# A change to a kernel

A Trainium2 kernel in raw Bass. Each change is traced through the code before it is run; then its result is given, and at the end why.

## The inputs

From the reference program:

~~~python
D_MODEL = 1024
BATCH = 1
SEQ = 1024
DEPTH = 1
CHUNK = 64
HEAD_DIM = 64
SWA_Q_HEADS = 8
SWA_KV_HEADS = 2
SWA_GROUP = SWA_Q_HEADS // SWA_KV_HEADS
SWA_WIDTH = SWA_Q_HEADS * HEAD_DIM
SWA_KV_WIDTH = SWA_KV_HEADS * HEAD_DIM
SWA_WINDOW = 128
SWA_WINDOW_CHUNKS = SWA_WINDOW // CHUNK
SB_HEADS = 8
SB_WIDTH = SB_HEADS * HEAD_DIM
SB_BLOCK = 128
ROPE_THETA = 10000.0
LN_EPS = 1e-5
DEEPNORM_ALPHA = (2.0 * DEPTH) ** 0.25
DEEPNORM_BETA = (8.0 * DEPTH) ** -0.25
COL_SIZES = (SWA_WIDTH, SWA_KV_WIDTH, SWA_KV_WIDTH, SWA_WIDTH,
             SB_WIDTH, SB_WIDTH, SB_WIDTH, SB_WIDTH,
             D_MODEL, D_MODEL)
IN_WIDTH = sum(COL_SIZES)
kernel_name = "hybrid_swa_sink_stickbreaking_gated_deepnorm"
_drawn_inputs = setup_inputs
def setup_inputs(seed: int = 0) -> dict:
    key = jax.random.key(seed)
    ks = jax.random.split(key, 9)
    f32 = jnp.float32
    x = jax.random.normal(ks[0], (BATCH, SEQ, D_MODEL), f32)
    w_in = jax.random.normal(ks[1], (DEPTH, D_MODEL, IN_WIDTH), f32) * D_MODEL ** -0.5
    b_in = 0.02 * jax.random.normal(ks[2], (DEPTH, IN_WIDTH), f32)
    sinks = 0.5 * jax.random.normal(ks[3], (DEPTH, SWA_Q_HEADS), f32)
    w_up_a = jax.random.normal(ks[4], (DEPTH, SWA_WIDTH, D_MODEL), f32) * (SWA_WIDTH ** -0.5) * DEEPNORM_BETA
    w_up_b = jax.random.normal(ks[5], (DEPTH, SB_WIDTH, D_MODEL), f32) * (SB_WIDTH ** -0.5) * DEEPNORM_BETA
    w_out = jax.random.normal(ks[6], (DEPTH, D_MODEL, D_MODEL), f32) * (D_MODEL ** -0.5) * DEEPNORM_BETA
    ln_g = 1.0 + 0.02 * jax.random.normal(ks[7], (DEPTH, D_MODEL), f32)
    ln_b = 0.02 * jax.random.normal(ks[8], (DEPTH, D_MODEL), f32)
    return {"x": x, "w_in": w_in, "b_in": b_in, "sinks": sinks, "w_up_a": w_up_a,
            "w_up_b": w_up_b, "w_out": w_out, "ln_g": ln_g, "ln_b": ln_b}
def setup_inputs(seed=0):
    import zlib
    import numpy as np
    out = dict(_drawn_inputs(seed))
    spreads = {}
    factors = {'b_in': 8.0, 'sinks': 8.0, 'w_up_a': 4.056, 'ln_g': 2.862, 'ln_b': 2.991}
    for name, (base, spread) in spreads.items():
        noise = np.random.default_rng([zlib.crc32(name.encode()), seed]).standard_normal(out[name].shape)
        drawn = base * np.exp(spread * noise) if base else spread * noise
        out[name] = __import__('jax').numpy.asarray(drawn.astype(out[name].dtype))
    for name, factor in factors.items():
        out[name] = (out[name] * factor).astype(out[name].dtype)
    return out
~~~

## The kernel

This version passes the check below. Parts that the changes do not touch are left out, as marked.

~~~python
from contextlib import ExitStack
import numpy as np
import concourse.bass as bass
from concourse import mybir
F32 = mybir.dt.float32
F32R = mybir.dt.float32r
ACT = mybir.ActivationFunctionType
ALU = mybir.AluOpType
AX_X = mybir.AxisListType.X
P = 128
SEQ = 1024
D = 1024
HD = 64
KT = D // P
SB = SEQ // P
HALF = 512
CHUNK = 64
NCHUNK = SEQ // CHUNK
GROUP = 4
PAIRS = 4
SCALE = HD ** -0.5
ALPHA = 2.0 ** 0.25
LN_EPS = 1e-5
K_A, V_A, Q_A, GATE_A = 0, 1, 2, 6
V_B0, GATE_B0, LOOP_B = 10, 11, 12
MG_0 = LOOP_B + 4 * PAIRS - 2
LOOP_U = MG_0 + 2
W_OUT = MG_0 + 3 * KT
N_TILES = W_OUT + KT
WARM_UP = 16
EARLY = 3
USE_U = MG_0
STEP_COLS = SEQ + P
T_GROUPS = 3
T_PAIR = 2 + 8 * T_GROUPS
def up_tile(j):
    return LOOP_U + 3 * j + 1 if j < KT - 1 else W_OUT - 1
def merge_tile(j, ab):
    return MG_0 + ab if j == 0 else LOOP_U + 3 * (j - 1) + 2 * ab
def out_bank(s, h):
    return (0, 6, 2, 4)[s % 4] + h
def mma3(pe, out, w_hi, w_lo, x_hi, x_lo, first, last):
    pe.matmul(out, w_hi, x_hi, start=first, stop=False)
    pe.matmul(out, w_hi, x_lo, start=False, stop=False)
    return pe.matmul(out, w_lo, x_hi, start=False, stop=last)
def build(nc, xt, xn, w, bias, cos, sin, sinks, ln_g, ln_b, out):
    with ExitStack() as ctx:
        def sb(name, shape, dt=F32, where=ctx):
            return where.enter_context(nc.sbuf_tensor(name, shape, dt))
        def sem(name):
            return ctx.enter_context(nc.semaphore(name))
        x_hi = sb("x_hi", [P, KT, SEQ], F32R)
        x_lo = sb("x_lo", [P, KT, SEQ], F32R)
        raw = sb("raw", [P, 2, D])
        w_hi = sb("w_hi", [P, 2, D], F32R)
        w_lo = sb("w_lo", [P, 2, D], F32R)
        o_t = sb("o_t", [P, KT, SEQ])
        v_t = sb("v_t", [P, SEQ])
# ... lines 59 to 61 left out
        sink_c = sb("sink_c", [P, GROUP])
        nsink_c = sb("nsink_c", [P, GROUP])
        small = sb("small", [P, 8, 8])
        eps_c = sb("eps_c", [P, 1])
        sig_m = sb("sig_m", [P, 6, HALF])
        sig_g = sig_m[:, 2, :]
        o_part = sig_m[:, 3, :]
        cos_t, sin_t = o_t[:, 0, :], o_t[:, 1, :]
        ps = ctx.enter_context(nc.psum_tensor("ps", [P, 8, HALF], F32))
        x_in = [sem(f"x_in{k}") for k in range(2 * KT)]
        raw_in = [sem(f"raw_in{i}") for i in range(2)]
        const_in = sem("const_in")
        first_in, first_hi, first_lo = sem("first_in"), sem("first_hi"), sem("first_lo")
        rope_in = sem("rope_in")
        ln_in = sem("ln_in")
        xn_in = [sem(f"xn_in{i}") for i in range(2)]
        k_dup = sem("k_dup")
        out_done = [sem(f"out_done{i}") for i in range(2)]
        masks = sem("masks")
        eps_set = sem("eps_set")
        ones_set, sink_set, stick_ones = sem("ones_set"), sem("sink_set"), sem("stick_ones")
        x_hi_done, x_lo_done = sem("x_hi_done"), sem("x_lo_done")
        hi_done, lo_first, lo_done = sem("hi_done"), sem("lo_first"), sem("lo_done")
        half_done = sem("half_done")
        bank_free = [sem("bank_free0"), sem("bank_free1")]
# ... lines 87 to 134 left out
        def step(k):
            h, j = k % 2, k // 2
            return h, j, SEQ - P * j, SB - 1 - j, P * (j + 1)
        @block.sync
        def _(sp):
            def load_w(n):
                if n >= 2:
                    if n - 2 <= W_OUT:
                        sp.wait_ge(lo_done, n - 1)
                    else:
                        sp.wait_ge(wo_lo, n - 2 - W_OUT)
                sp.dma_start(raw[:, n % 2, :], w[n]).then_inc(raw_in[n % 2], 16)
            def duplicate_keys(keys):
                for part in range(2):
                    for g in range(2):
                        have, want = slice(HD * g, HD * g + HD), slice(HD - HD * g, P - HD * g)
                        sp.dma_start(keys[want, part, g, :].bitcast(F32),
                                     keys[have, part, g, :].bitcast(F32)).then_inc(k_dup, 16)
            sp.dma_start(raw[:, 0, 0:HALF], w[0][:, 0:HALF]).then_inc(first_in, 16)
            for h in range(2):
                cols = slice(HALF * h, HALF * (h + 1))
                for k in range(KT):
                    if h == 0 and k == 2:
                        sp.dma_start(raw[:, 0, HALF:D], w[0][:, HALF:D]).then_inc(raw_in[0], 16)
                    sp.dma_start(o_t[:, k, cols], xt[k][:, cols]).then_inc(x_in[KT * h + k], 16)
                if h == 0:
                    for dst, src in ((bias_c, bias), (sink_c, sinks)):
                        sp.dma_start(dst[:], src).then_inc(const_in, 16)
                    load_w(1)
            sp.wait_ge(x_lo_done, KT + 2)
            sp.dma_start(cos_t, cos).then_inc(rope_in, 16)
            sp.dma_start(sin_t, sin).then_inc(rope_in, 16)
            load_w(2)
            load_w(3)
            for n in range(4, LOOP_B + 4):
                if n == 5:
                    sp.wait_ge(k_split, 4)
                    duplicate_keys(ka)
                load_w(n)
            for p in range(PAIRS):
                sp.wait_ge(bank_free[0], LOOP_B + 4 * p + 1)
                sp.wait_ge(bank_free[1], LOOP_B + 4 * p + 1)
                duplicate_keys(ks)
                if p < PAIRS - 1:
                    for i in range(4):
                        load_w(LOOP_B + 4 * (p + 1) + i)
            for n in range(LOOP_B + 4 * PAIRS, N_TILES):
                load_w(n)
            sp.wait_ge(m_set, 2 * KT)
            sp.dma_start(g_bc, ln_g).then_inc(ln_in, 16)
            sp.dma_start(b_bc, ln_b).then_inc(ln_in, 16)
            sp.wait_ge(wo_lo, KT - 1)
            def store_rows(s):
                for h in range(2):
                    cols = slice(HALF * h, HALF * (h + 1))
                    if s < SB - 1:
                        sp.wait_ge(ln_out, 2 * s + h + 1)
                    else:
                        sp.wait_ge(ln_last, h + 1)
                    sp.dma_start(out[s][:, cols], o_t[:, 2 + s % 2, cols]).then_inc(out_done[s % 2], 16)
            for s in range(SB):
                if s >= 2:
                    sp.wait_ge(r_set, 2 * (s - 1))
                sp.dma_start(raw[:, s % 2, :], xn[s]).then_inc(xn_in[s % 2], 16)
                if s >= 1:
                    store_rows(s - 1)
            store_rows(SB - 1)
            sp.wait_ge(out_done[0], 32 * (SB // 2))
            sp.wait_ge(out_done[1], 32 * (SB // 2))
        @block.gpsimd
        def _(pool):
# ... lines 206 to 210 left out
            pool.affine_select(out=later[:], in_=later[:], compare_op=ALU.is_gt, fill=0.0, base=0,
                               pattern=[[1, P]], channel_multiplier=-1).then_inc(masks, 1)
            def low_weights(n, parts=None):
                pool.wait_ge(hi_done, n + 1)
                for part in parts or (None,):
                    cols = slice(0, D) if part is None else slice(HALF * part, HALF * (part + 1))
                    pool.tensor_tensor(w_lo[:, n % 2, cols], raw[:, n % 2, cols],
                                       w_hi[:, n % 2, cols].bitcast(F32),
                                       ALU.subtract).then_inc(lo_first if part == 0 else lo_done, 1)
            def gate_product(p, h):
                cols = slice(HALF * h, HALF * (h + 1))
                pool.wait_ge(bank_free[h], GATE_B0 + 4 * p + 1)
                o = o_t[:, 4 + p, cols]
                pool.tensor_tensor(o, o, sig_g[:], ALU.mult).then_inc(gate_set, 1)
            def keeps(p, k, q):
                h, tb, n1, tb2, n2 = step(k)
                i = 8 * p + k
                at, m = ((0, n1), (n1, n2))[q]
                bt = beta[:, i % 2, at:at + m]
                pool.wait_ge((za_free, zb_free)[q], i + 1)
                pool.tensor_tensor(bt[:, 0:P], bt[:, 0:P], later[:], ALU.mult).then_inc(masked, 1)
                pool.wait_ge(masked, 2 * i + q + 1)
                if i >= 2:
                    pool.wait_ge(scanned, 2 * (i - 1))
                pool.tensor_scalar(keep[:, i % 2, at:at + m], bt, -1.0, 1.0, ALU.mult, ALU.add).then_inc(kept, 1)
            def store_out(p, k):
                h, tb, n1, tb2, n2 = step(k)
                i = 8 * p + k
                r = slice(HD * h, HD * h + HD)
                pool.wait_ge(o_free, i + 1)
                both = o_part[r, :].rearrange("p (q s t) -> p q s t", q=2, s=2)
                pool.tensor_tensor(both[:, :, 0, :], both[:, :, 0, :], both[:, :, 1, :],
                                  ALU.add).then_inc(o_summed, 1)
                pool.wait_ge(o_summed, i + 1)
                for q, t in ((0, tb), (1, tb2)):
                    o = o_t[r, 4 + p, P * t:P * (t + 1)]
                    pool.tensor_tensor(o, o, both[:, q, 0, :], ALU.mult).then_inc(o_set, 1)
                pool.wait_ge(o_set, 2 * (i + 1))
            pool.wait_ge(lo_done, 1)
            for n in range(1, LOOP_B + 1):
                low_weights(n)
            for h in range(2):
                gate_product(0, h)
            low_weights(LOOP_B + 1)
            pool.wait_ge(masks, 2)
            for p in range(PAIRS):
                n = LOOP_B + 4 * p
                if p > 0:
                    for k in range(5, 8):
                        store_out(p - 1, k)
                low_weights(n + 2)
                low_weights(n + 3)
                for k in range(8):
                    keeps(p, k, 0)
                    if k in (4, 5):
                        low_weights(n + 4, (k - 4,))
                    if k > 5 and p < PAIRS - 1:
                        gate_product(p + 1, k - 6)
                    keeps(p, k, 1)
                    if k >= 3:
                        pool.wait_ge(kept, 2 * (8 * p + k + 1))
                        if k == 3:
                            pool.wait_ge(gate_set, 2 * (p + 1))
                        if k == 4:
                            pool.wait_ge(lo_first, p + 1)
                        if k == 5:
                            pool.wait_ge(lo_done, n + 5)
                        if k > 5 and p < PAIRS - 1:
                            pool.wait_ge(gate_set, 2 * p + k - 3)
                        store_out(p, k - 3)
                low_weights(n + 5)
                pool.wait_ge(lo_done, n + 6)
            store_out(PAIRS - 1, 5)
            for k in range(EARLY):
                pool.wait_ge(oh_done, k + 1)
                pool.tensor_tensor(r_lo[:, k, :], o_t[:, k, :], r_hi[:, k, :].bitcast(F32),
                                   ALU.subtract).then_inc(oe_done, 1)
                if k == 1:
                    pool.wait_ge(oe_done, k + 1)
# ... lines 290 to 298 left out
                for h in range(2):
                    cols = slice(HALF * h, HALF * (h + 1))
                    y = o_t[:, 2 + s % 2, cols]
                    pool.wait_ge(ln_norm, 2 * s + h + 1)
                    pool.tensor_tensor(y, o_t[:, s % 2, cols], g_bc[:, cols], ALU.mult).then_inc(ln_gain, 1)
                    pool.wait_ge(ln_gain, 2 * s + h + 1)
                    pool.tensor_tensor(y, y, b_bc[:, cols], ALU.add).then_inc(ln_out, 1)
        @block.scalar
        def _(act):
            def tile_used(n):
                j, i = divmod(n - LOOP_U, 3)
                if n < LOOP_U:
                    act.wait_ge(half_done, 2 * n + 2)
                elif i == 1:
                    act.wait_ge(up_done, j + 1)
                else:
                    act.wait_ge(half_done, 2 * (USE_U + 2 * (j + 1) + i // 2) + 2)
            def weight_hi(n):
                act.wait_ge(raw_in[n % 2], 16 * (n // 2 + 1))
                if n >= 2:
                    tile_used(n - 2)
                act.activation(w_hi[:, n % 2, :], raw[:, n % 2, :], ACT.Copy).then_inc(hi_done, 1)
            def half(h):
                return slice(HALF * h, HALF * (h + 1))
            def b_of(n, lo=0, hi=P):
                return bias_c[lo:hi, n:n + 1]
            def rope_index(n, h):
                return 2 * (n if n == K_A else n - 1) + h
            def rope_swap(n, h):
                i = rope_index(n, h)
                act.wait_ge(half_done, 2 * n + h + 1)
                if i >= 2:
                    act.wait_ge(rope_done, i - 1)
                for q in range(4):
                    o = 32 * (q ^ 1)
                    act.activation(sig_m[o:o + 32, i % 2, :], ps[32 * q:32 * q + 32, h, :], ACT.Identity,
                                   bias=b_of(n, 32 * q, 32 * q + 32)).then_inc(swapped, 1)
            def rope_hi(n, h):
                i = rope_index(n, h)
                act.wait_ge(rope_done, i + 1)
                for g in range(2):
                    r = slice(HD * g, HD * g + HD)
                    rot = sig_m[r, 2 + i % 2, :]
                    if n == K_A:
                        dst, src = ka[r, 0, g, half(h)], rot
                    else:
                        dst = qa[r, g, 8 * h:8 * h + 8, n - Q_A, :]
                        src = rot.rearrange("p (c t) -> p c t", t=CHUNK)
                    act.activation(dst, src, ACT.Copy).then_inc(split_hi, 1)
            def head_hi(n, h, dst):
                act.wait_ge(half_done, 2 * n + h + 1)
                for g in range(2):
                    r = slice(HD * g, HD * g + HD)
                    act.activation(dst[r, g, half(h)], ps[r, h, :], ACT.Identity,
                                   bias=b_of(n, HD * g, HD * g + HD)).then_inc(split_hi, 1)
            def value_half(n, h):
                act.wait_ge(half_done, 2 * n + h + 1)
                act.activation(v_t[:, half(h)], ps[:, h, :], ACT.Identity,
                               bias=b_of(n)).then_inc(bank_free[h], 1)
            def gate_b_half(n, h):
                p = (n - GATE_B0) // 4
                act.wait_ge(half_done, 2 * n + h + 1)
                if p == 0:
                    act.wait_ge(ga_set, 1)
                act.activation(o_t[:, 4 + p, half(h)], ps[:, h, :], ACT.Identity, bias=b_of(n))
                if 2 * p + h > 0:
                    act.wait_ge(gate_set, 2 * p + h)
                act.activation(sig_g[:], ps[:, h, :], ACT.Sigmoid, bias=b_of(n)).then_inc(bank_free[h], 1)
            act.wait_ge(first_in, 16)
            act.activation(w_hi[:, 0, 0:HALF], raw[:, 0, 0:HALF], ACT.Copy).then_inc(first_hi, 1)
            for h in range(2):
                for k in range(KT):
                    if h == 0 and k == 2:
                        act.wait_ge(raw_in[0], 16)
                        act.activation(w_hi[:, 0, HALF:D], raw[:, 0, HALF:D], ACT.Copy).then_inc(hi_done, 1)
                    act.wait_ge(x_in[KT * h + k], 16)
                    act.activation(x_hi[:, k, half(h)], o_t[:, k, half(h)], ACT.Copy).then_inc(x_hi_done, 1)
                if h == 0:
                    weight_hi(1)
            act.wait_ge(const_in, 32)
            def window_group(i):
                act.wait_ge(tp_done, i + 1)
                src = ps[:, 5 + i % 2, :]
                full = 4 if i < 3 else 3
                ins = act.activation(v_win[:, 4 * i:4 * i + full, :].rearrange("p a b -> p (a b)"),
                                     src[:, 0:P * full], ACT.Copy)
                if i == 3:
                    ins = act.activation(v_win[0:CHUNK, NCHUNK - 1, :],
                                         src[0:CHUNK, P * 3:P * 4], ACT.Copy)
                ins.then_inc(tp_free, 1)
            before = None
            for n in range(0, GATE_A):
                if n > Q_A:
                    window_group(n - Q_A - 1)
                for h in range(2):
                    if n == V_A:
                        value_half(n, h)
                    else:
                        rope_swap(n, h)
                    if before:
                        rope_hi(*before)
                    before = None if n == V_A else (n, h)
                weight_hi(n + 2)
            rope_hi(*before)
            window_group(3)
            for c in range(NCHUNK + 2):
                if c >= 2:
                    i = c - 2
                    rows = P if i < NCHUNK - 1 else CHUNK
                    act.wait_ge(tp_done, 4 + i + 1)
                    if i >= 2:
                        act.wait_ge(oa_done, i - 1)
                    act.activation(prob_t[0:rows, i % 2, :], ps[0:rows, 5 + i % 2, :],
                                   ACT.Copy).then_inc(tp_free, 1)
                if c < NCHUNK:
                    if c % 2 == 0:
                        n, h = GATE_A + c // 4, (c % 4) // 2
                        act.wait_ge(half_done, 2 * n + h + 1)
                        act.activation(o_t[:, 4 + c // 4, half(h)], ps[:, h, :], ACT.Identity,
                                       bias=b_of(n)).then_inc(bank_free[h], 1)
                    if c % 4 == 3:
                        weight_hi(GATE_A + c // 4 + 2)
# ... lines 421 to 433 left out
            def gate_a_sigmoid(i):
                if i >= 2:
                    act.wait_ge(ga_set, i - 1)
                act.activation(beta[:, i % 2, 0:SEQ], o_t[:, 4 + i, :], ACT.Sigmoid).then_inc(ga_sig, 1)
# ... lines 438 to 444 left out
            def turned_hi(p, k, groups):
                for g in groups:
                    i = T_PAIR * p + 2 + T_GROUPS * k + g
                    nb = 4 if g < 2 else 1
                    act.wait_ge(tb_done, i + 1)
                    act.activation(w_t[:, 4 * g:4 * g + nb, 0, :],
                                   ps[:, 5 + i % 2, 0:P * nb].rearrange("p (a t) -> p a t", t=P),
                                   ACT.Copy).then_inc(tb_hi, 1)
            def values_hi(p):
                for g in range(2):
                    i = T_PAIR * p + g
                    act.wait_ge(tb_done, i + 1)
                    act.activation(v_n[:, 4 * g:4 * g + 4, :, 0, :],
                                   ps[:, 5 + i % 2, :].rearrange("p (a h d) -> p a h d", h=2, d=HD),
                                   ACT.Copy).then_inc(tb_hi, 1)
            def betas(p, k, q):
                h, tb, n1, tb2, n2 = step(k)
                i = 8 * p + k
                act.wait_ge(z_done, i + 1)
                dst = beta[:, i % 2, :]
                if i == 0:
                    act.wait_ge(ga_set, 4)
                if q == 0:
                    act.activation(dst[:, 0:n1], z_big[:, 0:n1], ACT.Sigmoid, scale=SCALE).then_inc(za_free, 1)
                else:
                    act.activation(dst[:, n1:n1 + n2], z_small[:, 0:n2], ACT.Sigmoid,
                                   scale=SCALE).then_inc(zb_free, 1)
            def copy_out(p, k):
                h = k % 2
                i = 8 * p + k
                act.wait_ge(o_done, i + 1)
                if i >= 1:
                    act.wait_ge(o_set, 2 * i)
                act.activation(o_part[HD * h:HD * h + HD, :], ps[HD - HD * h:P - HD * h, 7, :],
                               ACT.Copy).then_inc(o_copied, 1)
            def merge_gate(j, ab, h):
                act.wait_ge(half_done, 2 * (USE_U + 2 * j + ab) + h + 1)
                if ab == 0 and j >= 2:
                    act.wait_ge(m_set, 2 * (j - 2) + h + 1)
                if ab == 1 and j >= 1:
                    act.wait_ge(m_set, 2 * (j - 1) + h + 1)
                act.activation(sig_m[:, 4 * ab + (2 * (j % 2) if ab == 0 else 0) + h, :], ps[:, h, :],
                               ACT.Sigmoid, bias=b_of(merge_tile(j, ab))).then_inc(mg_sig, 1)
# ... lines 488 to 532 left out
            def branch_hi(k):
                act.activation(r_hi[:, k, :], o_t[:, k, :], ACT.Copy).then_inc(oh_done, 1)
            turned_hi(PAIRS - 1, 6, (0, 1))
            copy_out(PAIRS - 1, 5)
# ... lines 537 to 557 left out
            def merged_hi(k):
                act.activation(x_hi[:, k, :], o_t[:, k, :], ACT.Copy).then_inc(mh_done, 1)
            def w_out_hi(k):
                n = W_OUT + k
                act.wait_ge(raw_in[n % 2], 16 * (n // 2 + 1))
                act.activation(r_hi[:, k, :], raw[:, n % 2, :], ACT.Copy).then_inc(wo_hi, 1)
            act.wait_ge(m_set, 2 * (KT - 1))
            merged_hi(0)
# ... lines 566 to 582 left out
        def _(dve):
            def half(h):
                return slice(HALF * h, HALF * (h + 1))
            def b_of(n, lo=0, hi=P):
                return bias_c[lo:hi, n:n + 1]
            def rope_index(n, h):
                return 2 * (n if n == K_A else n - 1) + h
            def rotate(n, h):
# ... lines 591 to 595 left out
                dve.scalar_tensor_tensor(out=t_cos, in0=ps[:, h, :], scalar=b_of(n), in1=cos_t[:, half(h)],
                                         op0=ALU.add, op1=ALU.mult).then_inc(bank_free[h], 1)
                dve.tensor_tensor(t_swap, t_swap, sin_t[:, half(h)], ALU.mult).then_inc(dve_rope, 1)
                dve.wait_ge(bank_free[h], n + 1)
                dve.wait_ge(dve_rope, i + 1)
                if i >= 2:
                    dve.wait_ge(split_hi, 2 * (i - 1))
                dve.tensor_tensor(t_rot, t_cos, t_swap, ALU.add).then_inc(rope_done, 1)
            def rope_lo(n, h):
                i = rope_index(n, h)
                dve.wait_ge(rope_done, i + 1)
                for g in range(2):
# ... lines 608 to 611 left out
                    if n == K_A:
                        dve.tensor_tensor(ka[r, 1, g, half(h)], rot, ka[r, 0, g, half(h)].bitcast(F32),
                                          ALU.subtract).then_inc(k_split, 1)
                    else:
                        dve.tensor_tensor(
                            qa[o, g, 8 * h:8 * h + 8, n - Q_A, :], rot.rearrange("p (c t) -> p c t", t=CHUNK),
                            qa[r, g, 8 * h:8 * h + 8, n - Q_A, :].bitcast(F32),
                            ALU.subtract).then_inc(q_split, 1)
            ROPE_HI = 2 * 2 * 5
            def head_lo(p, n, h, dst, is_key):
                i = ROPE_HI + 8 * p + (0 if is_key else 4) + 2 * h
                dve.wait_ge(split_hi, i + 2)
                for g in range(2):
                    r = slice(HD * g, HD * g + HD)
                    o = slice(HD - HD * g, P - HD * g)
                    if is_key:
                        hi_part, to = dst[r, 0, g, half(h)], dst[r, 1, g, half(h)]
                    else:
                        hi_part, to = dst[r, g, half(h)], dst[o, g, half(h)]
                    ins = dve.scalar_tensor_tensor(out=to, in0=ps[r, h, :], scalar=b_of(n, HD * g, HD * g + HD),
                                                   in1=hi_part.bitcast(F32), op0=ALU.add, op1=ALU.subtract)
                ins.then_inc(bank_free[h], 1)
            dve.memset(eps_c[:], LN_EPS).then_inc(eps_set, 1)
            dve.wait_ge(first_hi, 1)
            dve.tensor_tensor(w_lo[:, 0, 0:HALF], raw[:, 0, 0:HALF], w_hi[:, 0, 0:HALF].bitcast(F32),
                              ALU.subtract).then_inc(first_lo, 1)
            for h in range(2):
                for k in range(KT):
                    if h == 0 and k == 2:
                        dve.wait_ge(hi_done, 1)
                        dve.tensor_tensor(w_lo[:, 0, HALF:D], raw[:, 0, HALF:D],
                                          w_hi[:, 0, HALF:D].bitcast(F32), ALU.subtract).then_inc(lo_done, 1)
                    dve.wait_ge(x_hi_done, KT * h + k + 1)
                    dve.tensor_tensor(x_lo[:, k, half(h)], o_t[:, k, half(h)], x_hi[:, k, half(h)].bitcast(F32),
                                      ALU.subtract).then_inc(x_lo_done, 1)
            dve.wait_ge(const_in, 32)
            dve.tensor_scalar(nsink_c[:], sink_c[:], -1.0, None, ALU.mult).then_inc(sink_set, 1)
            dve.wait_ge(rope_in, 32)
            before = None
            for n in range(0, GATE_A):
                if n != V_A:
                    for h in range(2):
                        rotate(n, h)
                        if before:
                            rope_lo(*before)
                        before = (n, h)
            rope_lo(*before)
            def prob_norm(c):
                keys = P if c < NCHUNK - 1 else CHUNK
                sm = small[:, c % 2 * 3:c % 2 * 3 + 3, :]
                dve.wait_ge(za_exp, 5 * (c + 1))
                dve.tensor_tensor(sm[:, 2, 0:4], sm[:, 2, 0:4], sm[:, 2, 4:8], ALU.add).then_inc(za_sum, 1)
                dve.wait_ge(za_sum, 2 * c + 1)
                dve.reciprocal(sm[:, 2, 0:4], sm[:, 2, 0:4]).then_inc(za_sum, 1)
                dve.wait_ge(za_sum, 2 * c + 2)
                pr = prob[:, c % 3, :].rearrange("p (a k) -> p a k", k=P)[:, :, 0:keys]
                dve.tensor_tensor(pr, pr, sm[:, 2, 0:4].unsqueeze(2).to_broadcast([P, 4, keys]),
                                  ALU.mult).then_inc(za_p, 1)
# ... lines 670 to 691 left out
            def gate_a_product(i):
                dve.wait_ge(ga_sig, i + 1)
                sg = beta[:, i % 2, 0:SEQ]
                dve.tensor_tensor(sg, sg, o_t[:, 4 + i, :], ALU.mult).then_inc(ga_mul, 1)
                dve.wait_ge(ga_mul, i + 1)
                if i == 0:
                    dve.wait_ge(oa_free, NCHUNK)
                dve.tensor_tensor(o_t[:, i, :], o_t[:, i, :], sg, ALU.mult).then_inc(ga_set, 1)
# ... lines 700 to 703 left out
            def parts(k):
                h, tb, n1, tb2, n2 = step(k)
                return (stick_a, 0, n1), (stick_b, n1, n2)
            def scan(p, k, q):
                i = 8 * p + k
                stick, at, m = parts(k)[q]
                kp = keep[:, i % 2, at:at + m]
                dve.wait_ge(kept, 2 * i + q + 1)
                if i > 0:
                    dve.wait_ge(w_ready, 2 * (i - 1) + q + 1)
                dve.tensor_tensor_scan(stick[:, 1:m + 1], kp, kp, 1.0,
                                       ALU.mult, ALU.bypass).then_inc(scanned, 1)
            def break_sticks(p, k):
                i = 8 * p + k
                for q, (stick, at, m) in enumerate(parts(k)):
                    bt = beta[:, i % 2, at:at + m]
                    dve.wait_ge(scanned, 2 * i + q + 1)
                    dve.tensor_tensor(bt, bt, stick[:, 0:m], ALU.mult).then_inc(w_ready, 1)
            def turned_lo(p, k, groups):
                for g in groups:
                    i = T_PAIR * p + 2 + T_GROUPS * k + g
                    nb = 4 if g < 2 else 1
                    dve.wait_ge(tb_hi, i + 1)
                    dve.tensor_tensor(w_t[:, 4 * g:4 * g + nb, 1, :],
                                      ps[:, 5 + i % 2, 0:P * nb].rearrange("p (a t) -> p a t", t=P),
                                      w_t[:, 4 * g:4 * g + nb, 0, :].bitcast(F32),
                                      ALU.subtract).then_inc(tb_free, 1)
            def values_lo(p):
                for g in range(2):
                    i = T_PAIR * p + g
                    dve.wait_ge(tb_hi, i + 1)
                    dve.tensor_tensor(v_n[:, 4 * g:4 * g + 4, :, 1, :],
                                      ps[:, 5 + i % 2, :].rearrange("p (a h d) -> p a h d", h=2, d=HD),
                                      v_n[:, 4 * g:4 * g + 4, :, 0, :].bitcast(F32),
                                      ALU.subtract).then_inc(tb_free, 1)
            def sum_out(p, k):
                h, i = k % 2, 8 * p + k
                r = slice(HD * h, HD * h + HD)
                dve.wait_ge(o_copied, i + 1)
                dve.tensor_tensor(o_part[r, :], ps[r, 7, :], o_part[r, :], ALU.add).then_inc(o_free, 1)
            def step_low(p, k):
                if 1 <= k <= 8:
                    scan(p, k - 1, 0)
                if k >= 3:
                    turned_lo(p, k - 3, (2,))
                if 1 <= k <= 8:
                    scan(p, k - 1, 1)
                    break_sticks(p, k - 1)
                if k >= 2:
                    turned_lo(p, k - 2, (0, 1))
                if k >= 3:
                    sum_out(p, k - 3)
# ... lines 756 to 777 left out
            for k in range(EARLY, KT):
# ... lines 779 to 781 left out
                dve.tensor_tensor(r_lo[:, k, :], o_t[:, k, :], r_hi[:, k, :].bitcast(F32),
                                  ALU.subtract).then_inc(ol_done, 1)
            def merge(j):
                dve.wait_ge(up_done, j + 1)
                dve.wait_ge(mg_sig, 4 * j + 4)
                for h in range(2):
                    sig_a, sig_b = sig_m[:, 2 * (j % 2) + h, :], sig_m[:, 4 + h, :]
                    dve.tensor_tensor(sig_a, sig_a, ps[:, 2 + h, :], ALU.mult).then_inc(ya_mul, 1)
                    dve.tensor_tensor(sig_b, sig_b, ps[:, 4 + h, :], ALU.mult).then_inc(yb_mul, 1)
                    dve.wait_ge(ya_mul, 2 * j + h + 1)
                    dve.wait_ge(yb_mul, 2 * j + h + 1)
                    dve.tensor_tensor(o_t[:, j, half(h)], sig_a, sig_b, ALU.add).then_inc(m_set, 1)
            def merged_lo(k):
                dve.wait_ge(mh_done, k + 1)
                dve.tensor_tensor(x_lo[:, k, :], o_t[:, k, :], x_hi[:, k, :].bitcast(F32),
                                  ALU.subtract).then_inc(ml_done, 1)
            def w_out_lo(k):
                dve.wait_ge(wo_hi, k)
                dve.tensor_tensor(r_lo[:, k, :], raw[:, (W_OUT + k) % 2, :], r_hi[:, k, :].bitcast(F32),
                                  ALU.subtract).then_inc(wo_lo, 1)
            for j in range(KT - 1):
                merge(j)
# ... lines 804 to 813 left out
            for s in range(SB):
# ... lines 815 to 819 left out
                for h in range(2):
# ... lines 821 to 826 left out
                    dve.wait_ge(r_set, 2 * s + h + 1)
                    dve.bn_stats(bn[:, h, :], r[:, half(h)]).then_inc(ln_chain, 1)
                chain += 2
                dve.wait_ge(ln_chain, chain)
# ... lines 831 to 838 left out
            dve.wait_ge(out_done[s % 2], 32 * (s // 2))
            for h in range(2):
                dve.wait_ge(ln_norm, 2 * s + h + 1)
                dve.tensor_tensor(y[:, half(h)], r[:, half(h)], g_bc[:, half(h)], ALU.mult).then_inc(ln_chain, 1)
                chain += 1
                dve.wait_ge(ln_chain, chain)
                dve.tensor_tensor(y[:, half(h)], y[:, half(h)], b_bc[:, half(h)], ALU.add).then_inc(ln_last, 1)
        @block.tensor
        def _(pe):
            def chunk(n, q, use=None, split=False):
                use = n if use is None else use
                h, s = q // 2, n % 2
                if n == 0 and q == 0:
                    pe.wait_ge(first_lo, 1)
                elif q == 0 or n == 0:
                    pe.wait_ge(lo_done, n + 1)
                if q % 2 == 0:
                    if use > USE_U:
                        pe.wait_ge(mg_sig, 2 * (use - 1 - USE_U) + h + 1)
                    elif use > 0:
                        pe.wait_ge(bank_free[h], use)
                for k in range(4 * (q % 2), 4 * (q % 2) + 4):
                    if n == 0:
                        pe.wait_ge(x_lo_done, KT * h + k + 1)
                    wk = slice(P * k, P * (k + 1))
                    xs = slice(HALF * h, HALF * (h + 1))
                    last = mma3(pe, ps[:, h, :], w_hi[:, s, wk], w_lo[:, s, wk], x_hi[:, k, xs],
                                x_lo[:, k, xs], k == 0, k == KT - 1)
                if q % 2 == 1:
                    last.then_inc(half_done, 1)
            def t_bank(i):
                if i >= 2:
                    pe.wait_ge(tp_free, i - 1)
                return ps[:, 5 + i % 2, :]
            pe.wait_ge(masks, 2)
            for _ in range(WARM_UP):
                pe.transpose(ps[:, 7, 0:P], ident[:], ident[:])
            for n in range(0, GATE_A):
                for q in range(4):
                    chunk(n, q)
                if n == Q_A:
                    pe.wait_ge(masks, 2)
                    for h in range(2):
                        pe.wait_ge(bank_free[h], V_A + 1)
                if n >= Q_A:
                    i = n - Q_A
                    bank = t_bank(i)
                    for b_ in range(4):
                        c = 4 * i + b_
                        keys = P if c < NCHUNK - 1 else CHUNK
                        last = pe.transpose(bank[0:keys, P * b_:P * (b_ + 1)],
                                            v_t[:, CHUNK * c:CHUNK * c + keys], ident[:])
                    last.then_inc(tp_done, 1)
            def fill(i):
                chunk(GATE_A + i // 4, i % 4)
            fill(0)
            fill(1)
            for c in range(NCHUNK + 3):
                if 2 <= c < NCHUNK + 2:
# ... lines 898 to 901 left out
                    for cb in range(4):
                        last = pe.transpose(bank[0:keys, P * cb:P * (cb + 1)],
                                            prob[:, i % 3, P * cb:P * cb + keys], ident[:])
                    last.then_inc(tp_done, 1)
                fill(c + 2)
                if c < NCHUNK:
# ... lines 908 to 913 left out
                    for g in range(2):
                        for pr in range(2):
# ... lines 916 to 918 left out
                            for part in range(2):
                                last = pe.matmul(o, q_, ka[:, part, g, CHUNK * c:CHUNK * c + keys],
                                                 start=part == 0, stop=part == 1)
                    last.then_inc(za_done, 1)
                if c >= 3:
                    i = c - 3
# ... lines 925 to 929 left out
                    for g in range(2):
                        last = pe.matmul(ps[HD * g:HD * g + HD, bank, 0:4 * CHUNK],
                                         v_win[0:keys, i, HD * g:HD * g + HD],
                                         prob_t[0:keys, i % 2, 2 * P * g:2 * P * (g + 1)],
                                         start=True, stop=True)
                    last.then_inc(oa_done, 1)
            for q in range(1, 4):
                chunk(GATE_B0, q)
            def tb_bank(i):
                if i >= 2:
                    pe.wait_ge(tb_free, i - 1)
                else:
                    pe.wait_ge(tp_free, 4 + NCHUNK)
                return ps[:, 5 + i % 2, :]
            def turn(p, k, groups):
                i = 8 * p + k
                for g in groups:
                    pe.wait_ge(w_ready, 2 * (i + 1))
                    bank = tb_bank(T_PAIR * p + 2 + T_GROUPS * k + g)
                    for b_ in range(4 * g, min(4 * g + 4, SB + 1)):
                        at = P * (b_ % 4)
                        last = pe.transpose(bank[:, at:at + P], beta[:, i % 2, P * b_:P * (b_ + 1)], ident[:])
                    last.then_inc(tb_done, 1)
            def scores(p, k):
                h, tb, n1, tb2, n2 = step(k)
# ... lines 955 to 958 left out
                for z, t, width in ((z_big, tb, n1), (z_small, tb2, n2)):
                    for at in range(0, width, HALF):
                        m = min(HALF, width - at)
                        for part in range(2):
                            last = pe.matmul(z[:, at:at + m], qs[:, h, P * t:P * (t + 1)],
                                             ks[:, part, h, P * t + at:P * t + at + m],
                                             start=part == 0, stop=part == 1)
                last.then_inc(z_done, 1)
            def values(p, k, blocks):
                h, tb, n1, tb2, n2 = step(k)
# ... lines 969 to 981 left out
                if SB in blocks:
                    last.then_inc(o_done, 1)
            FIRST, LAST = range(SB), (SB,)
            def last_steps(p, n, use):
                turn(p, 6, (0, 1))
                values(p, 5, LAST)
                chunk(n, 1, use)
                turn(p, 6, (2,))
                values(p, 6, FIRST)
                chunk(n, 2, use)
                turn(p, 7, (0, 1))
                values(p, 6, LAST)
                chunk(n, 3, use)
                turn(p, 7, (2,))
                values(p, 7, FIRST)
            for p in range(PAIRS):
# ... lines 998 to 1006 left out
                for h in range(2):
                    pe.wait_ge(bank_free[h], V_B0 + 4 * p + 1)
                for g in range(2):
                    bank = tb_bank(T_PAIR * p + g)
                    for b_ in range(4 * g, 4 * g + 4):
                        last = pe.transpose(bank[:, P * (b_ % 4):P * (b_ % 4) + P], v_t[:, P * b_:P * (b_ + 1)],
                                            ident[:])
                    last.then_inc(tb_done, 1)
                for q in range(1, 4):
                    chunk(n + 1, q)
                for k in range(8):
# ... lines 1018 to 1029 left out
                    if k == 0:
                        pe.wait_ge(k_dup, 64 * (p + 2))
                        for h in range(2):
                            pe.wait_ge(bank_free[h], n + 2)
                    if k >= 2:
                        turn(p, k - 2, (2,))
# ... lines 1036 to 1072 left out
            def w_out_parts(k, h):
                ws = slice(HALF * h, HALF * (h + 1))
                if k == 0:
                    return w_hi[:, W_OUT % 2, ws], w_lo[:, W_OUT % 2, ws]
                return r_hi[:, k, ws], r_lo[:, k, ws]
# ... lines 1078 to 1108 left out
    def heads(base, i):
        return np.concatenate([base + HD * (GROUP * g + i) + np.arange(HD) for g in range(2)])
# ... lines 1111 to 1123 left out
def kernel(x, w_in, b_in, sinks, w_up_a, w_up_b, w_out, ln_g, ln_b):
# ... lines 1125 to 1140 left out
    half = HD // 2
    freq = np.float32(10000.0) ** (-np.arange(half, dtype=np.float32) / np.float32(half))
    angle = (freq[:, None] * np.arange(SEQ, dtype=np.float32)[None, ::-1]).astype(np.float64)
    cos = np.tile(np.cos(angle), (4, 1)).astype(np.float32)
    sin = np.tile(np.concatenate([-np.sin(angle), np.sin(angle)]), (2, 1)).astype(np.float32)
# ... lines 1146 to 1153 left out
    args = [nc.dram_tensor(f"in_{k}", a.shape, mybir.dt.from_np(a.dtype), kind="ExternalInput").ap()
            for k, a in arrays.items()]
    out = nc.dram_tensor("out_0", (SB, P, D), F32, kind="ExternalOutput").ap()
# ... lines 1157 to 1160 left out
~~~

## The check

Each version is built for the chip and then run in the instruction-level simulator with its race detector on. The run must end, and the outputs must be finite and agree with the reference within bounds. A version can fail by a data race, a semaphore race, a deadlock, NaN or inf, wrong values, a read of memory that it has not written, or a refusal by the build. The simulator fills memory that was never written with NaN and refuses most reads of bytes that still belong to an earlier tile.

## Change 1, to the kernel above

~~~diff
--- before.py
+++ after.py
@@ -35,6 +35,8 @@
 T_PAIR = 2 + 8 * T_GROUPS
 def up_tile(j):
     return LOOP_U + 3 * j + 1 if j < KT - 1 else W_OUT - 1
+def halves_done(n, h):
+    return 2 * h + n + 1 if n <= V_A else 2 * n + h + 1
 def merge_tile(j, ab):
     return MG_0 + ab if j == 0 else LOOP_U + 3 * (j - 1) + 2 * ab
 def out_bank(s, h):
@@ -158,9 +160,10 @@
                         sp.dma_start(raw[:, 0, HALF:D], w[0][:, HALF:D]).then_inc(raw_in[0], 16)
                     sp.dma_start(o_t[:, k, cols], xt[k][:, cols]).then_inc(x_in[KT * h + k], 16)
                 if h == 0:
+                    sp.dma_start(raw[:, 1, 0:HALF], w[1][:, 0:HALF]).then_inc(first_in, 16)
+                    sp.dma_start(raw[:, 1, HALF:D], w[1][:, HALF:D]).then_inc(raw_in[1], 16)
                     for dst, src in ((bias_c, bias), (sink_c, sinks)):
                         sp.dma_start(dst[:], src).then_inc(const_in, 16)
-                    load_w(1)
             sp.wait_ge(x_lo_done, KT + 2)
             sp.dma_start(cos_t, cos).then_inc(rope_in, 16)
             sp.dma_start(sin_t, sin).then_inc(rope_in, 16)
@@ -246,8 +249,8 @@
                     o = o_t[r, 4 + p, P * t:P * (t + 1)]
                     pool.tensor_tensor(o, o, both[:, q, 0, :], ALU.mult).then_inc(o_set, 1)
                 pool.wait_ge(o_set, 2 * (i + 1))
-            pool.wait_ge(lo_done, 1)
-            for n in range(1, LOOP_B + 1):
+            pool.wait_ge(lo_done, 2)
+            for n in range(2, LOOP_B + 1):
                 low_weights(n)
             for h in range(2):
                 gate_product(0, h)
@@ -261,11 +264,11 @@
                 low_weights(n + 2)
                 low_weights(n + 3)
                 for k in range(8):
-                    keeps(p, k, 0)
                     if k in (4, 5):
                         low_weights(n + 4, (k - 4,))
                     if k > 5 and p < PAIRS - 1:
                         gate_product(p + 1, k - 6)
+                    keeps(p, k, 0)
                     keeps(p, k, 1)
                     if k >= 3:
                         pool.wait_ge(kept, 2 * (8 * p + k + 1))
@@ -308,7 +311,7 @@
             def tile_used(n):
                 j, i = divmod(n - LOOP_U, 3)
                 if n < LOOP_U:
-                    act.wait_ge(half_done, 2 * n + 2)
+                    act.wait_ge(half_done, halves_done(n, 1))
                 elif i == 1:
                     act.wait_ge(up_done, j + 1)
                 else:
@@ -326,7 +329,7 @@
                 return 2 * (n if n == K_A else n - 1) + h
             def rope_swap(n, h):
                 i = rope_index(n, h)
-                act.wait_ge(half_done, 2 * n + h + 1)
+                act.wait_ge(half_done, halves_done(n, h))
                 if i >= 2:
                     act.wait_ge(rope_done, i - 1)
                 for q in range(4):
@@ -352,8 +355,10 @@
                     act.activation(dst[r, g, half(h)], ps[r, h, :], ACT.Identity,
                                    bias=b_of(n, HD * g, HD * g + HD)).then_inc(split_hi, 1)
             def value_half(n, h):
-                act.wait_ge(half_done, 2 * n + h + 1)
-                act.activation(v_t[:, half(h)], ps[:, h, :], ACT.Identity,
+                act.wait_ge(half_done, halves_done(n, h))
+                if n == V_A:
+                    act.wait_ge(bank_free[h], 1)
+                act.activation(v_t[:, half(h)], ps[:, 2 + h if n == V_A else h, :], ACT.Identity,
                                bias=b_of(n)).then_inc(bank_free[h], 1)
             def gate_b_half(n, h):
                 p = (n - GATE_B0) // 4
@@ -364,17 +369,20 @@
                 if 2 * p + h > 0:
                     act.wait_ge(gate_set, 2 * p + h)
                 act.activation(sig_g[:], ps[:, h, :], ACT.Sigmoid, bias=b_of(n)).then_inc(bank_free[h], 1)
-            act.wait_ge(first_in, 16)
-            act.activation(w_hi[:, 0, 0:HALF], raw[:, 0, 0:HALF], ACT.Copy).then_inc(first_hi, 1)
+            def first_weights_hi(n, h):
+                act.wait_ge(raw_in[n] if h else first_in, 16 if h else 16 * (n + 1))
+                act.activation(w_hi[:, n, half(h)], raw[:, n, half(h)],
+                               ACT.Copy).then_inc(hi_done if h else first_hi, 1)
+            first_weights_hi(0, 0)
             for h in range(2):
                 for k in range(KT):
                     if h == 0 and k == 2:
-                        act.wait_ge(raw_in[0], 16)
-                        act.activation(w_hi[:, 0, HALF:D], raw[:, 0, HALF:D], ACT.Copy).then_inc(hi_done, 1)
+                        first_weights_hi(0, 1)
                     act.wait_ge(x_in[KT * h + k], 16)
                     act.activation(x_hi[:, k, half(h)], o_t[:, k, half(h)], ACT.Copy).then_inc(x_hi_done, 1)
                 if h == 0:
-                    weight_hi(1)
+                    first_weights_hi(1, 0)
+                    first_weights_hi(1, 1)
             act.wait_ge(const_in, 32)
             def window_group(i):
                 act.wait_ge(tp_done, i + 1)
@@ -387,17 +395,21 @@
                                          src[0:CHUNK, P * 3:P * 4], ACT.Copy)
                 ins.then_inc(tp_free, 1)
             before = None
-            for n in range(0, GATE_A):
+            for h in range(2):
+                rope_swap(K_A, h)
+                if h == 1:
+                    weight_hi(Q_A)
+                value_half(V_A, h)
+                rope_hi(K_A, h)
+            weight_hi(Q_A + 1)
+            for n in range(Q_A, GATE_A):
                 if n > Q_A:
                     window_group(n - Q_A - 1)
                 for h in range(2):
-                    if n == V_A:
-                        value_half(n, h)
-                    else:
-                        rope_swap(n, h)
+                    rope_swap(n, h)
                     if before:
                         rope_hi(*before)
-                    before = None if n == V_A else (n, h)
+                    before = (n, h)
                 weight_hi(n + 2)
             rope_hi(*before)
             window_group(3)
@@ -632,18 +644,21 @@
                                                    in1=hi_part.bitcast(F32), op0=ALU.add, op1=ALU.subtract)
                 ins.then_inc(bank_free[h], 1)
             dve.memset(eps_c[:], LN_EPS).then_inc(eps_set, 1)
-            dve.wait_ge(first_hi, 1)
-            dve.tensor_tensor(w_lo[:, 0, 0:HALF], raw[:, 0, 0:HALF], w_hi[:, 0, 0:HALF].bitcast(F32),
-                              ALU.subtract).then_inc(first_lo, 1)
+            def first_weights_lo(n, h):
+                dve.wait_ge(hi_done if h else first_hi, n + 1)
+                dve.tensor_tensor(w_lo[:, n, half(h)], raw[:, n, half(h)], w_hi[:, n, half(h)].bitcast(F32),
+                                  ALU.subtract).then_inc(lo_done if h else first_lo, 1)
+            first_weights_lo(0, 0)
             for h in range(2):
                 for k in range(KT):
                     if h == 0 and k == 2:
-                        dve.wait_ge(hi_done, 1)
-                        dve.tensor_tensor(w_lo[:, 0, HALF:D], raw[:, 0, HALF:D],
-                                          w_hi[:, 0, HALF:D].bitcast(F32), ALU.subtract).then_inc(lo_done, 1)
+                        first_weights_lo(0, 1)
                     dve.wait_ge(x_hi_done, KT * h + k + 1)
                     dve.tensor_tensor(x_lo[:, k, half(h)], o_t[:, k, half(h)], x_hi[:, k, half(h)].bitcast(F32),
                                       ALU.subtract).then_inc(x_lo_done, 1)
+                if h == 0:
+                    first_weights_lo(1, 0)
+                    first_weights_lo(1, 1)
             dve.wait_ge(const_in, 32)
             dve.tensor_scalar(nsink_c[:], sink_c[:], -1.0, None, ALU.mult).then_inc(sink_set, 1)
             dve.wait_ge(rope_in, 32)
@@ -848,11 +863,12 @@
             def chunk(n, q, use=None, split=False):
                 use = n if use is None else use
                 h, s = q // 2, n % 2
-                if n == 0 and q == 0:
-                    pe.wait_ge(first_lo, 1)
-                elif q == 0 or n == 0:
+                bank = 2 + h if n == V_A else h
+                if n <= V_A and q == 0:
+                    pe.wait_ge(first_lo, n + 1)
+                elif q == 0 or n <= V_A:
                     pe.wait_ge(lo_done, n + 1)
-                if q % 2 == 0:
+                if q % 2 == 0 and n != V_A:
                     if use > USE_U:
                         pe.wait_ge(mg_sig, 2 * (use - 1 - USE_U) + h + 1)
                     elif use > 0:
@@ -862,7 +878,7 @@
                         pe.wait_ge(x_lo_done, KT * h + k + 1)
                     wk = slice(P * k, P * (k + 1))
                     xs = slice(HALF * h, HALF * (h + 1))
-                    last = mma3(pe, ps[:, h, :], w_hi[:, s, wk], w_lo[:, s, wk], x_hi[:, k, xs],
+                    last = mma3(pe, ps[:, bank, :], w_hi[:, s, wk], w_lo[:, s, wk], x_hi[:, k, xs],
                                 x_lo[:, k, xs], k == 0, k == KT - 1)
                 if q % 2 == 1:
                     last.then_inc(half_done, 1)
@@ -873,7 +889,11 @@
             pe.wait_ge(masks, 2)
             for _ in range(WARM_UP):
                 pe.transpose(ps[:, 7, 0:P], ident[:], ident[:])
-            for n in range(0, GATE_A):
+            for h in range(2):
+                for n in (K_A, V_A):
+                    chunk(n, 2 * h)
+                    chunk(n, 2 * h + 1)
+            for n in range(Q_A, GATE_A):
                 for q in range(4):
                     chunk(n, q)
                 if n == Q_A:
~~~

### Trace

1. The hunks in order:
 - `halves_done(n, h)` is new. It computes thresholds on `half_done`.
 - sync: `load_w(1)` becomes two DMAs into `raw[:, 1, ...]`, one on `first_in` and one on `raw_in[1]`.
 - gpsimd: `low_weights` now starts at tile 2, behind `lo_done` 2.
 - gpsimd: `keeps(p, k, 0)` moves below `low_weights(n + 4, ...)` and `gate_product`.
 - scalar: `tile_used`, `rope_swap` and `value_half` use `halves_done`. V_A is read from banks 2 and 3.
 - scalar: `first_weights_hi` covers tiles 0 and 1 by halves on `first_in`, `first_hi`, `raw_in` and `hi_done`. The first projection loop is reordered.
 - vector: `first_weights_lo` covers both tiles on `first_lo` and `lo_done`.
 - tensor: V_A goes to bank 2+h, with new waits, and the order is K0, V0, K1, V1.

2. Are the `half_done` thresholds right? The PE now finishes K_A h0 (1), V_A h0 (2), K_A h1 (3), V_A h1 (4). `2 * h + n + 1` gives K: 1, 3 and V: 2, 4. Tile 2 then gives 5, 6 from `2 * n + h + 1`. `tile_used(0)` waits 3 and `tile_used(1)` waits 4, each the last half of that tile. A later tile such as 6 still gives 13, 14. These counts close.

3. Banks 2 and 3: V_A has no `bank_free` wait in `chunk`. The warm-up uses bank 7 only, so there is no earlier tenant. Each half begins with `start` at k == 0 in its own bank. ACT reads `ps[:, 2 + h, :]` after `half_done` 2 or 4. The next tile, Q_A, waits `bank_free[h] >= 2` before each half. Both halves' waits come before the first printed transposes at `n == Q_A`, and the attention follows those, so later users of banks 2 and 3 come after the ACT read.

4. `bank_free[h]` has two incrementing engines here. DVE's `rotate(K_A, h)` raises it to 1, and `value_half` first executes `act.wait_ge(bank_free[h], 1)` and then raises it to 2. ACT therefore cannot satisfy DVE's own `bank_free[h] >= 1`. Q_A's increment to 3 follows the PE's wait for 2. The value sequence is ordered.

5. Can the new ACT order block? It is `rope_swap(K_A,0)`, `value_half(V_A,0)`, `rope_hi(K_A,0)`, `rope_swap(K_A,1)`, `weight_hi(2)`, `value_half(V_A,1)`, `rope_hi(K_A,1)`, `weight_hi(3)`. `value_half` at h=0 needs `rotate(K_A,0)`, which needs the swapped bank and `rope_in`. SP issues the rope tables after `x_lo_done` 10, which DVE reaches in its h=1 loop. `weight_hi(2)` needs `raw_in[0]` 32. SP's `load_w(2)` waits `lo_done >= 1`, already given by tile 0. `weight_hi(3)` needs `lo_done >= 2`, given by DVE. No cycle appears in the printed lines. Part of `rotate` is left out.

6. The low parts: `first_weights_lo(n, 0)` waits `first_hi` n+1, and `(n, 1)` waits `hi_done` n+1. `first_hi` values 1 and 2 both come from ACT in order, as do `hi_done` 1 and 2. DVE raises `lo_done` to 1 and 2. Pool waits for 2 before tile 2 raises it to 3. PE for V_A waits `first_lo` 2 at q=0 and `lo_done` 2 at q=1 and later. K_A waits 1 and 1. The first half of each weight slot covers k = 0..3 and the second k = 4..7, matching q. Operands are the same kinds of SBUF slices as before, in slots 0 and 1, and PSUM bank 3 is inside the tensor.

7. Now the DMA counts on `first_in`. SP's first instruction is `sp.dma_start(raw[:, 0, 0:HALF], w[0][:, 0:HALF]).then_inc(first_in, 16)`. After it come eight x loads for h=0, with the second half of `w[0]` before k = 2. Then comes `sp.dma_start(raw[:, 1, 0:HALF], w[1][:, 0:HALF]).then_inc(first_in, 16)`. ACT's first wait is `first_in >= 16`, from `first_weights_hi(0, 0)`, and it reads `raw[:, 0, 0:HALF]`.
 Does anything keep the second DMA from being issued before the first has landed? Between the two instructions SP executes no `wait_ge` at all; the first is `sp.wait_ge(x_lo_done, KT + 2)`, further down. Both DMAs can therefore be in flight with one semaphore.

8. Does issue order on one queue help? "DMA: Bandwidth & Descriptors" in the Trainium skill says that a DMA's 16 counts are posted one by one by up to 16 independent SDMA engines, and that two DMAs in flight on one semaphore can fill each other's count. It also says that completion is not FIFO per issuing engine. So `first_in` may read 16 as, for example, 12 from tile 0 and 4 from tile 1. ACT would then copy rows of `raw[:, 0, 0:HALF]` that have not landed. The wait for 16 can be met by a mixture of increments. The intervening x loads make that unlikely in time but do not order anything.

9. Is this pattern already present under another name? `const_in` takes two DMAs, but its waits are for 32, the full total. Each x piece has its own `x_in` semaphore. `raw_in[1]` receives tile 1 and then tile 3, and `load_w(3)` first waits `lo_done >= 2`, which follows ACT's wait on the first 16 through `hi_done` and DVE. Before the change `first_in` had exactly one DMA. The only partial wait with a second unordered DMA behind it is the new one. The wait for 32 at n = 1 is a total and is sound.

10. The moved `keeps(p, k, 0)`: at k = 4 and 5 Pool waits `hi_done >= n + 5` first; at k = 6 and 7 it waits `bank_free[h] >= GATE_B0 + 4 * (p + 1) + 1`. Could that cycle through `scan(p, k, 0)`? DVE's `step_low(p, 8)` does `scan(p, 7, 0)` and then `turned_lo(p, 5, (2,))`, on which `values(p, 5, LAST)` and `copy_out(p, 5)` depend. A cycle would arise if ACT's gate half 1 stood behind `copy_out(p, 5)`. The ACT loop and the middle of the PE loop are left out, so this stays open as a secondary risk. Its counts `masked` and `kept` still rise in order q=0, q=1.

11. Weighing: the thresholds, banks 2 and 3 and the engine-side increments close. The fault at the very start is the sharing of `first_in`: increments from two unordered DMAs can meet the wait for 16. It exists on every build of this program, lies before any pair loop, and is a property of ordering that the race detector looks for even if the simulated data happen to land in time. The accompanying early read of `raw` would be a data race in consequence, but the ambiguous wait is the direct fault. The possible deadlock from step 10 is later and unproven. The forecast is a semaphore race on `first_in`.

Verdict before the run: it fails with a semaphore race (chance of passing: 10 in 100).

### Result

The version failed with a semaphore race.

~~~text
SemaphoreRace: SP (I-62) increments semaphore 119:first_in from 16 to 32 and is not ordered after Activation (I-1026)'s wait for it >= 16, which can be met by SP (I-52) (incremented it to 16) and also by this update: on hardware the wait may pass after either.
~~~

## Trying a fix

Steps 7 and 8 already found this: SP (I-52) is the first-half load of tile 0, SP (I-62) that of tile 1, and Activation (I-1026) is the wait for `first_in` >= 16 at n = 0. Tile 1's half needs its own semaphore; an SP wait would instead hold back later loads.

~~~diff
--- before.py
+++ after.py
@@ -75,4 +75,5 @@
         const_in = sem("const_in")
         first_in, first_hi, first_lo = sem("first_in"), sem("first_hi"), sem("first_lo")
+        second_in = sem("second_in")
         rope_in = sem("rope_in")
         ln_in = sem("ln_in")
@@ -161,5 +162,5 @@
                     sp.dma_start(o_t[:, k, cols], xt[k][:, cols]).then_inc(x_in[KT * h + k], 16)
                 if h == 0:
-                    sp.dma_start(raw[:, 1, 0:HALF], w[1][:, 0:HALF]).then_inc(first_in, 16)
+                    sp.dma_start(raw[:, 1, 0:HALF], w[1][:, 0:HALF]).then_inc(second_in, 16)
                     sp.dma_start(raw[:, 1, HALF:D], w[1][:, HALF:D]).then_inc(raw_in[1], 16)
                     for dst, src in ((bias_c, bias), (sink_c, sinks)):
@@ -371,5 +372,5 @@
                 act.activation(sig_g[:], ps[:, h, :], ACT.Sigmoid, bias=b_of(n)).then_inc(bank_free[h], 1)
             def first_weights_hi(n, h):
-                act.wait_ge(raw_in[n] if h else first_in, 16 if h else 16 * (n + 1))
+                act.wait_ge(raw_in[n] if h else (first_in, second_in)[n], 16)
                 act.activation(w_hi[:, n, half(h)], raw[:, n, half(h)],
                                ACT.Copy).then_inc(hi_done if h else first_hi, 1)
~~~

`first_in` and `second_in` each receive one DMA of 16 and serve one wait for 16, so neither wait can be met by another load. The second halves stay on `raw_in`, whose later loads wait for `lo_done`. One more semaphore is needed. The main risk is a fault hidden so far: the moved `keeps(p, k, 0)` could deadlock through left-out loops, though `keeps(p, k, 1)` already stood behind the same waits. A pass is likely. Chance of passing: 85 in 100.

The patched version passed the check.

The run confirms that the split between `first_in` and `second_in` clears the race and that no second fault stood behind it in the simulator; the patched version was not run on a chip. The patch cures the fault. It adds no wait and keeps the early half loads, at the price of one semaphore. The moved `keeps` and the new projection order ran in the same build, so neither was tested alone.

## Why change 1 failed

For a wait for at least a count, an increment that the wait did not count but that can also meet it must be ordered after the wait or after the increments that it counted. Tile 1's half load had neither order. "DMA: Bandwidth & Descriptors" in the Trainium skill gives the chip side, so a chip could be harmed (not run). Before change 1, `first_in` had one DMA, and tile 1 went through `load_w(1)` on `raw_in[1]`.

The trace in hindsight. The forecast was right, and by the reported cause. Step 7 decided it and step 8 added the completion rule. Step 8's remark that the x loads make the mixture unlikely in time is a guess about timing. Step 9's claim that this was the only such wait could not cover the lines left out. Steps 5 and 10 rested in part on left-out lines. Step 10's possible deadlock comes from the moved `keeps(p, k, 0)`, which the patched version keeps. That version ran to its end, so the doubt is settled for the simulator. The same run agrees with the ACT order of step 5, the thresholds of step 2 and the use of banks 2 and 3 in step 3. None of this is settled for the chip.

To carry over. When a change adds an increment to a semaphore that already has a wait for a smaller count, check that the new increment is ordered after that wait or after the increments that the wait counts. For a second DMA, later position on the same queue does not give that order.
